# A change to a kernel

A Trainium2 kernel in raw Bass. Each change is traced through the code before it is run; then its result is given, and at the end why.

## The inputs

From the reference program:

~~~python
D_MODEL = 1024
BATCH = 1
SEQ = 256
DEPTH = 2
N_MIXERS = 2
RET_QK_DIM = 256
RET_HEADS = D_MODEL // RET_QK_DIM
RET_V_DIM = 2 * RET_QK_DIM
RET_QK = RET_HEADS * RET_QK_DIM
RET_V = RET_HEADS * RET_V_DIM
RET_CHUNK = 128
ROPE_BASE = 10000.0
DILATED_PAIRS = ((128, 1), (512, 4), (2048, 16))
ATT_GROUPS = 3
ATT_HEAD_DIM = 64
ATT_HEADS = D_MODEL // ATT_HEAD_DIM
ATT_GROUP_W = ATT_HEADS * ATT_HEAD_DIM
BAND_BLOCK = 128
NUM_BUCKETS = 32
MAX_DISTANCE = 2048
D_FF = ((8 * D_MODEL + 3 * 256 - 1) // (3 * 256)) * 256
DEEPNORM_ALPHA = (2 * DEPTH) ** 0.25
DEEPNORM_BETA = (8 * DEPTH) ** -0.25
LN_EPS = 1e-5
GN_EPS = 1e-5
D_MIX = D_MODEL
ATT_HEADS_2 = 8
ATT_HD = 64
D_ATT = ATT_HEADS_2 * ATT_HD
D_CONV = 256
CONV_GROUPS = 4
CONV_K = 31
D_RNN = 256
RNN_BLOCKS = 4
RNN_BD = D_RNN // RNN_BLOCKS
RNN_CONV_K = 4
RG_C = 8.0
Q_BLOCK = 128
EPS = 1e-6
Q0, Q1 = 0, D_ATT
K0, K1 = Q1, Q1 + D_ATT
V0, V1 = K1, K1 + D_ATT
F0, F1 = V1, V1 + ATT_HEADS_2
R0, R1 = C1, C1 + D_RNN
def setup_inputs(seed=0):
    out = dict(first_inputs(seed))
    for name, value in second_inputs(seed + 1).items():
        if name != "x":
            out[name + "_2"] = value
    return out
def setup_inputs(seed=0):
    import zlib
    import numpy as np
    out = dict(_drawn_inputs(seed))
    spreads = {}
    factors = {'rel_bias': 2.99,
     'norm1_g_2': 4.299,
     'conv_dw_b_2': 11.632,
     'conv_ln_g_2': 42.876,
     'conv_ln_b_2': 44.051,
     'rg_conv_b_2': 2.8,
     'rg_b_r_2': 24.07,
     'rg_b_i_2': 8.0,
     'norm2_g_2': 29.693,
     'final_g_2': 35.296}
    for name, (base, spread) in spreads.items():
        noise = np.random.default_rng([zlib.crc32(name.encode()), seed]).standard_normal(out[name].shape)
        drawn = base * np.exp(spread * noise) if base else spread * noise
        out[name] = __import__('jax').numpy.asarray(drawn.astype(out[name].dtype))
    for name, factor in factors.items():
        out[name] = (out[name] * factor).astype(out[name].dtype)
    return out
~~~

## The kernel

This version passes the check below. Parts that the changes do not touch are left out, as marked.

~~~python
from contextlib import ExitStack
import numpy as np
import concourse.bass as bass
from concourse import mybir
F32 = mybir.dt.float32
F32R = mybir.dt.float32r
U32 = mybir.dt.uint32
ACT = mybir.ActivationFunctionType
ALU = mybir.AluOpType
AX = mybir.AxisListType.X
P = 128
T = 256
D = 1024
DB = D // P
TILE = 1024
NC_T = T // P
RH, RQ, RV = 4, 256, 512
RVB = RH * RV // P
FF = 2816
FU = FF // P // 2
G3, AH, HD = 3, 16, 64
# ... lines 22 to 36 left out
RET_V, RET_QK, RET_G, RET_O = 16, 16, 32, 48
FFN_TILES = 6 * FU
ATT_TILES = 80
# ... lines 40 to 42 left out
START = {"ret": 0, "ffn0": 64, "att": 64 + FFN_TILES, "ffn1": 64 + FFN_TILES + ATT_TILES}
# ... lines 44 to 46 left out
EV = {"ret": 0, "ffn0": 32, "att": 32 + 4 * FU, "ffn1": 32 + 4 * FU + 48}
EV["b0"] = EV["ffn1"] + 4 * FU
EV["b1"] = EV["b0"] + 161
B_FIRST, B_VALUES, B_REST = [0, 5, 6, 1, 3, 2, 4], 17, [9, 13, 10, 14, 11, 15, 12, 16, 7, 8]
# ... lines 51 to 62 left out
def build(nc, stream, x_in, consts, ret_c, att_c, vecs, rg_w, keys, scratch, out):
    with ExitStack() as ctx:
        def sb(name, cols, dt=F32):
            return ctx.enter_context(nc.sbuf_tensor(name, [P, *cols], dt))
        def sem(name):
# ... lines 68 to 74 stand in the diff
        wl = [low[:, i, :, :] for i in range(4)]
        wh = [sb(f"wh{i}", [DB, P], F32R) for i in range(4)]
        mh, ml = sb("mh", [4, T], F32R), sb("ml", [4, T], F32R)
        cst = sb("cst", [NCONST])
        vec = sb("vec", [NVEC])
        pickT = sb("pickT", [3, T])
        picks = sb("picks", [2240])
        rate = sb("rate", [4])
        head_rows = sb("head_rows", [H2], F32R)
        ident_r, tri_r, decay_r = mh[:, 0, 0:P], mh[:, 0, P:T], ml[:, 0, :]
        unused = picks[:, 2239:2240]
        ps = ctx.enter_context(nc.psum_tensor("ps", [P, 8, 512], F32))
        ps_a, ps_t, ps_x = ps[:, 0:4, :], ps[:, 4:6, :], ps[:, 6:8, :]
        acc = ps_a.rearrange("p a (b t) -> p (a b) t", b=2)
        def ar(off, *shape):
            n = int(np.prod(shape))
            v = arena[:, off:off + n]
            if len(shape) == 2:
                v = v.rearrange("p (a b) -> p a b", a=shape[0])
            elif len(shape) == 3:
                v = v.rearrange("p (a b c) -> p a b c", a=shape[0], b=shape[1])
            elif len(shape) == 4:
                v = v.rearrange("p (a b c d) -> p a b c d", a=shape[0], b=shape[1], c=shape[2])
            return v
# ... lines 99 to 111 left out
        qk, vt, sg = ar(12288, 16, T), ar(16384, NC_T, RH * RV), ar(20480, RVB, T)
# ... lines 113 to 115 left out
        fg, fu, fm = ar(8192, 2, 512), ar(9216, 2, 512), ar(10240, 2, 512)
        aq, ak, av = ar(8192, 24, T), ar(14336, 24, T), ar(20480, NC_T, G3 * D)
        ac = ar(26624, NATT)
        bv = ar(27904, G3, 384)
        bs = ar(2112, 4, G3, T)
        probs_at = [ar(29056 if n < 2 else 5184, 2, 1152)[:, n % 2, :] for n in range(4)]
        turned_at = [ar(31360, 1152), ar(27904, 1152)]
        scores_at = [[ps[:, 3 * n:3 * n + 3, :].rearrange("p a b -> p (a b)")[:, 768 * s:768 * (s + 1)].rearrange(
            "p (g j) -> p g j", g=G3) for s in range(2)] for n in range(2)]
# ... lines 125 to 130 stand in the diff
        fz = ar(11264, 6, T)
        ca, cg = ar(12800, 2, T), ar(13312, 2, T)
        cpad, cy = ar(13824, 2, T + 32), ar(14400, 2, T)
        xrp, xc = ar(14912, 2, T + 4), ar(15440, 2, T)
        gg, rr, ri = ar(15952, 2, T), ar(16464, 2, T), ar(16976, 2, T)
        la, aa, th, mu, bt, hs = (ar(17488 + 512 * i, 2, T) for i in range(6))
        csq, cstd = ar(20560, 2, T), ar(21072, 2, T)
        spw = ar(0, 8, 4)
        bd = ar(21632, 2, 2, P)
# ... lines 140 to 166 left out
        raw_ready = [sem(f"raw_ready{i}") for i in range(4)]
        w_hi, w_lo, mm_done, evac = sem("w_hi"), sem("w_lo"), sem("mm_done"), sem("evac")
        m_hi, m_lo = sem("m_hi"), sem("m_lo")
        const_in, vec_in, x_in_s, retc_in, attc_in = sem("const_in"), sem("vectors_in"), sem("x_in"), sem("retc_in"), sem("attc_in")
        x_turned, x_hi, x_lo = sem("x_turned"), sem("x_hi"), sem("x_lo")
        v_rows = [sem(f"value_rows{c}") for c in range(NC_T)]
        dve_step, act_step = sem("dve_step"), sem("act_step")
        n_acc0, n_row, n_mu, n_zc, n_std, n_by, n_turned, n_hi, n_lo, n_up = (
            sem(f"norm_{s}") for s in "first_chunk residual mean centred std diagonal turned "
            "hi lo updated".split())
        rows_in_vec, rows_copied, rows_stored, ln_in = (
            sem(f"norm_rows_{s}") for s in "turned copied stored loaded".split())
        rope_mm, rope_done = sem("rope_mm"), sem("rope_done")
# ... lines 180 to 185 stand in the diff
        a_s, a_b, a_m1, a_m, a_e, a_p, a_t, a_tc, a_o, a_oc, a_hi, a_lo = (
            sem(f"att_{s}") for s in "scores biased max1 max exp probs turned turned_copied out out_copied hi lo".split())
        z_done, cum_done = sem("forget_z"), sem("forget_cum")
        z_abs, z_ln = sem("forget_abs"), sem("forget_ln")
        cv_y, cv_mean, cv_cen, cv_sq, cv_var, cv_std, cv_n, cv_o = (
            sem(f"conv_{s}") for s in "y mean centred squares var std normed out".split())
        bd_in, xc_done, rg_mm, rg_sig, rg_la, rg_exp, rg_m2, rg_mult, rg_o = (
            sem(s) for s in "bd_in rnn_x rnn_mm rnn_sigmoid rnn_log_a rnn_exp rnn_m2 rnn_mult rnn_out".split())
        sp_abs, sp_exp = sem("rate_abs"), sem("rate_exp")
        mask_in, rows_in = sem("mask_rounded"), sem("head_rows_in")
        cv_hi, cv_lo, rg_hi, rg_lo = sem("conv_hi"), sem("conv_lo"), sem("rnn_hi"), sem("rnn_lo")
        k_in, p_s, p_sc, pick_step, p_exp, p_e, p_t, p_tc = (
            sem(s) for s in "keys_in peer_scores peer_scores_copied peer_pick_step peer_exp "
            "peer_picked peer_turned peer_turned_copied".split())
        g_hot, g_gated = sem("peer_onehots"), sem("peer_gated_rows")
        g_mm, g_mul = sem("peer_gates"), sem("peer_weighted")
        g_put, g_late = sem("peer_gates_put"), sem("peer_late_weighted")
        o_ready, o_stored = sem("out_ready"), sem("out_stored")
# ... lines 204 to 209 left out
        split_before = [8 * sum(j not in (3, 8) for j in range(k)) for k in range(10)]
# ... lines 211 to 217 left out
        def _(sp):
# ... lines 219 to 236 left out
            def one_by_one(first, sources):
                for b, g in enumerate(sources, first):
                    sp.wait_ge(mm_done, b - 3)
                    load(b % 4, g)
                    rows_behind(b)
            def in_order(first, end):
                a, z = (first + 3) // 4, end // 4
                one_by_one(first, range(first, 4 * a))
                with sp.Fori(a, z) as i:
                    for s in range(4):
                        sp.wait_ge(mm_done, i * 4 + (s - 3))
                        load(s, i * 4 + s)
                one_by_one(4 * z, range(4 * z, end))
            def in_parts(first, parts):
                for b, (g, part) in enumerate(parts, first):
                    if b >= 4:
                        sp.wait_ge(mm_done, b - 3)
# ... lines 254 to 282 left out
        def _(pool):
# ... lines 284 to 296 left out
            pool.wait_ge(n_lo, split_before[1])
# ... lines 298 to 306 left out
            for k in range(2):
                pool.wait_ge(n_lo, split_before[5 + 2 * k])
                pool.dma_start(bd, rg_w[k]).then_inc(bd_in, 16)
                pool.wait_ge(n_lo, split_before[6 + 2 * k])
# ... lines 311 to 318 left out
        def _(act):
# ... lines 320 to 325 left out
            def hi(b, i=None, body=0):
                if i is None and b >= TILES:
                    return
                n = 0 if i is None else i
                act.wait_ge(raw_ready[b % 4], 16 * (b // 4 + 1) + n * (4 * body))
                if b >= 4:
                    act.wait_ge(mm_done, (b - 3) + n * body)
                A(wh[b % 4][:, :, :], raw[:, b % 4, :].rearrange("p (a b) -> p a b", a=DB), ACT.Copy) \
                    .then_inc(w_hi, 1)
            def evacuate(g, e, dst, func=ACT.Copy, i=None, body=0, ebody=0, scale=1.0, bias=None,
                         src=None, rows=P, back=False):
                n = 0 if i is None else i
                act.wait_ge(mm_done, g + 1 + n * body)
                src = ps_t[0:rows, e % 2, 0:T] if src is None else src
                if back:
                    src = src.rearrange("p (c t) -> p c t", c=NC_T)[:, :, ::-1]
                    dst = dst.rearrange("p (c t) -> p c t", c=NC_T)
                kw = {} if bias is None else {"bias": bias}
                A(dst, src, func, scale=scale, **kw).then_inc(evac, 1)
            def run(g0, e0, count, dst, **kw):
                func = kw.get("func", ACT.Copy)
                with act.Fori(0, count // 4) as i:
                    if func != ACT.Copy:
                        A(unused, ones[:, 0:1], func)
# ... lines 350 to 355 stand in the diff
                    if m % 4 == 3:
                        n = m // 4
                        act.wait_ge(mm_done, g0 + m + 1)
                        A(dst[:, 0, 512 * n:512 * (n + 1)], ps_a[:, 2 * ((n0 + n) % 2), :], ACT.Copy) \
                            .then_inc(v_rows[0], 1)
            def one(ap, n):
                return ap[:, bass.ds(n, 1), :].rearrange("p a b -> p (a b)")
            def pair_hi(src, u, i=None, step=0, tile=0, body=0):
                n = 0 if i is None else i
                if tile:
                    act.wait_ge(mm_done, tile + n * body)
                s = 2 * (u % 2)
                A(mh[:, s:s + 2, :], src, ACT.Copy).then_inc(m_hi, 1)
            def norm(k, nxt=None):
                kind, source, gain, bias = NORMS[k]
                eps = V_EPS1 if kind == "ln" else V_EPS2
                A(unused, ones[:, 0:1], ACT.Sqrt)
                for c in range(NC_T):
                    if kind == "ln":
                        act.wait_ge(n_mu, 2 * ln_before[k] + c + 1)
                    elif source is None:
                        act.wait_ge(n_up, 2 * ln_before[k - 1] + c + 1)
                    else:
                        act.wait_ge(n_row, row_before[k] + c + 1)
                    centre = {"bias": nst[:, c, 1:2]} if kind == "ln" else {}
                    link(A(squares, xr[:, c, :], ACT.Square, accum_out=nst[:, c, 2:3], **centre))
                    A(nst[:, c, 3:4], nst[:, c, 2:3], ACT.Sqrt, bias=vec[:, eps:eps + 1], scale=1.0 / D) \
                        .then_inc(n_std, 1)
                    if nxt is not None:
                        hi(nxt + c)
                if k in (3, 8):
                    return
                for b in range(DB):
                    act.wait_ge(n_turned, split_before[k] + b + 1)
                    if kind == "ln":
                        A(xh[:, b, :], zT[b], ACT.Identity, bias=vec[:, bias + b:bias + b + 1]).then_inc(n_hi, 1)
                    else:
                        A(xh[:, b, :], zT[b], ACT.Copy, scale=vec[:, gain + b:gain + b + 1]).then_inc(n_hi, 1)
# ... lines 394 to 396 left out
            for g in range(4):
                act.wait_ge(x_turned, g + 1)
                A(xh[:, 2 * g:2 * g + 2, :], acc[:, 2 * g:2 * g + 2, :], ACT.Copy).then_inc(x_hi, 1)
            act.wait_ge(rows_in_vec, 1)
            A(vec_rows[0:104, :], ps_x[0:104, 0, 0:P], ACT.Copy).then_inc(rows_copied, 1)
            act.wait_ge(sp_abs, 1)
            A(spw[:, 2, :], spw[:, 1, :], ACT.Exp, scale=-1.0).then_inc(sp_exp, 1)
            for m in range(16):
                hi(m + 2)
                if m % 4 == 3:
                    h = m // 4
                    v = vt[:, 0, RV * h:RV * (h + 1)]
                    act.wait_ge(mm_done, m + 1)
                    link(A(v, ps_a[:, 2 * (h % 2), :], ACT.Copy, accum_out=nst[:, 0, 0:1]))
# ... lines 411 to 417 stand in the diff
                    act.wait_ge(r_var, h)
                A(rsq, acc[:, 4 * (h % 2):4 * (h % 2) + 4, :], ACT.Square).then_inc(r_sq, 1)
            def ret_std(h):
                act.wait_ge(r_var, h + 1)
                A(rstat[:, h % 2, 0, :], ps_x[:, 1, 0:T], ACT.Sqrt, bias=vec[:, V_EPS1:V_EPS1 + 1],
# ... lines 423 to 429 stand in the diff
                    ret_std(n // 3 - 1)
                if n == 6:
# ... lines 432 to 434 left out
            for j in range(12):
                hi(RET_O + j + 2)
# ... lines 437 to 440 left out
            for j in range(12, 14):
                hi(RET_O + j + 2)
            norm(0, START["ffn0"])
            def ffn(k):
                name = f"ffn{k}"
                g0, e0, u0 = START[name], EV[name], PAIR[name]
# ... lines 447 to 454 stand in the diff
                    pair_hi(fm[:, u % 2, :].rearrange("p (a t) -> p a t", a=2), u0 + u, i, 2, tile, 12)
                a_tiles(g0, e0, 0)
                pair(0, g0)
                with act.Fori(0, (FU - 1) // 2) as i:
                    A(unused, ones[:, 0:1], ACT.Silu)
                    for v in range(2):
                        b = g0 + 4 + 6 * v
                        a_tiles(b, e0 + 4 + 4 * v, v + 1, i)
                        hi(b + 4 + 2, i, 12)
                        pair(v + 1, b, i)
                        hi(b + 5 + 2, i, 12)
            ffn(0)
            norm(1, START["att"])
            g0, e0 = START["att"], EV["att"]
# ... lines 469 to 478 stand in the diff
                    act.wait_ge(b_vec, 1)
                    for g in range(G3):
                        A(bv[0:AH, g, :], ps_a[0:AH, g, 0:384], ACT.Copy).then_inc(b_vecc, 1)
# ... lines 482 to 491 left out
            def turned(h):
                dst = turned_at[h % 2]
                act.wait_ge(a_t, h + 1)
                A(dst[:, 0:512], ps[:, turn_bank(h), :], ACT.Copy).then_inc(a_tc, 1)
                A(dst[:, 512:1024], ps[:, 6, :], ACT.Copy).then_inc(a_tc, 1)
                A(dst[:, 1024:1152], ps[:, 7, 0:P], ACT.Copy).then_inc(a_tc, 1)
            def outs(p):
                act.wait_ge(a_o, 2 * p + 2)
                A(ao[:, p, :].rearrange("p (c t) -> p c t", c=NC_T),
                  ps[:, 7, T:2 * T].rearrange("p (c t) -> p c t", c=NC_T)[:, :, ::-1], ACT.Copy).then_inc(a_oc, 2)
            def outs_hi(p):
                act.wait_ge(a_oc, 2 * p + 2)
                A((mh if p < 4 else xh)[:, p, :], ao[:, p, :], ACT.Copy).then_inc(a_hi, 1)
# ... lines 505 to 546 left out
            for k in range(2):
# ... lines 548 to 566 left out
                def turned2(h):
                    act.wait_ge(a_t, n0 + h + 1)
                    A(p2T[h % 2], ps_x[:, 0, 0:384], ACT.Copy).then_inc(a_tc, 1)
                def out2(j):
                    act.wait_ge(a_o, n0 + 2 * j + 2)
                    A(o2[:, j, :], ps_x[:, 1, 0:T], ACT.Copy).then_inc(a_oc, 2)
                def heads_hi(j):
                    act.wait_ge(a_oc, n0 + 2 * j + 2)
                    A((mh[:, 1 + j, :] if j < 3 else xh[:, 3, :]), o2[:, j, :], ACT.Copy).then_inc(a_hi, 1)
                for p in range(27):
                    hi(g0 + p + 2)
                    if p < 7 or 11 <= p < 21:
                        dst, func, kw = dsts[B_FIRST[p] if p < 7 else B_REST[p - 11]]
                        evacuate(g0 + p, e0 + (p if p < 7 else p - 4), dst, func, **kw)
                    j = (p - 13) // 2
                    if p == 1:
                        A(ident_r, ident, ACT.Copy).then_inc(mask_in, 1)
                        A(tri_r, tri, ACT.Copy).then_inc(mask_in, 1)
# ... lines 585 to 595 left out
                    elif p == 8:
                        act.wait_ge(rg_la, k + 1)
                        A(aa, la, ACT.Exp).then_inc(rg_exp, 1)
                        A(th, la, ACT.Tanh, scale=-1.0).then_inc(rg_exp, 1)
                    elif p == 10:
                        act.wait_ge(mm_done, g0 + 11)
                        A(v2[:, 0, :], ps_a[:, 2, :], ACT.Copy).then_inc(v_rows[0], 1)
                    elif 13 <= p < 23 and p % 2:
# ... lines 604 to 611 left out
                        else:
                            act.wait_ge(rg_o, k + 1)
                            A(xh[:, 6:8, :], o2[:, 6:8, :], ACT.Copy).then_inc(rg_hi, 1)
# ... lines 615 to 623 left out
                    elif p == 24:
                        act.wait_ge(cv_var, k + 1)
                        A(cstd[:, 0, :], ps_t[:, 1, 0:T], ACT.Sqrt, bias=vec[:, V_EPS2:V_EPS2 + 1],
                          scale=1.0 / 256).then_inc(cv_std, 1)
                    elif p == 25:
# ... lines 629 to 634 left out
                        A(xh[:, 4:6, :], o2[:, 4:6, :], ACT.Copy).then_inc(cv_hi, 1)
# ... lines 636 to 662 left out
                for c in range(NC_T):
                    A(pickT[:, 0:3, c * P:(c + 1) * P], ps_x[:, c, 0:384].rearrange("p (a b) -> p a b", a=3),
                      ACT.Copy).then_inc(p_tc, 1)
# ... lines 666 to 668 left out
                def gate_rows(n):
# ... lines 670 to 672 left out
                    for j in range(4):
                        t = 4 * n + j
                        ins = A(gated[n % 3][:, j, :], oh[n % 2][:, j, :].bitcast(F32), ACT.Copy,
                                scale=gT[:, t:t + 1])
                    ins.then_inc(g_gated, 1)
                def late_hidden(n):
                    g, m, known = gu + U_FREE + n, U_FREE + n, min(4 * n, T)
                    act.wait_ge(mm_done, g + 1)
# ... lines 681 to 687 left out
                    ins.then_inc(evac, 1)
                def put_gates(n):
                    first = U_FREE + n + 1
                    act.wait_ge(g_mm, U_STEPS * k + n + 1)
                    A(hid[:, first:NK, 4 * n:4 * n + 4],
                      ps_a[:, n % 4, :].rearrange("p (t m) -> p m t", t=4)[:, first:NK, :], ACT.Copy).then_inc(g_put, 1)
# ... lines 694 to 718 left out
        def _(dve):
# ... lines 720 to 726 left out
            def lo(b, i=None, body=0):
                if i is None and b >= TILES:
                    return
                n = 0 if i is None else i
# ... lines 731 to 740 stand in the diff
                s = 2 * (u % 2)
                V.tensor_tensor(ml[:, s:s + 2, :], src, mh[:, s:s + 2, :].bitcast(F32), ALU.subtract) \
                    .then_inc(m_lo, 1)
            def residual(k, c):
                ln = NORMS[k][0] == "ln"
                total = {"accum_out": nst[:, c, 0:1]} if ln else {}
                return V.scalar_tensor_tensor(out=xr_halves[:, c, :, :], in0=xr_halves[:, c, :, :],
                                              scalar=ALPHA if ln else 1.0, in1=acc_rows[:, c, :, :],
                                              op0=ALU.mult, op1=ALU.add, **total)
            def norm(k, nxt=None):
                kind, source, gain, bias = NORMS[k]
                ln, split = kind == "ln", k not in (3, 8)
                def chunk_row(c):
                    if source == "acc":
                        if c == 0:
                            dve.wait_ge(n_acc0, acc_before[k] + 1)
                        else:
                            dve.wait_ge(mm_done, acc_tiles(k))
# ... lines 759 to 762 left out
                def centred(c):
# ... lines 764 to 766 left out
                    V.scalar_tensor_tensor(out=zc[:, c, :], in0=xr[:, c, :], scalar=nst[:, c, 1:2],
                                           in1=ln_rows[:, 0, :], op0=ALU.add, op1=ALU.mult).then_inc(n_zc, 1)
# ... lines 769 to 773 left out
                def updated(c):
                    V.scalar_tensor_tensor(out=xr[:, c, :], in0=zc[:, c, :], scalar=nst[:, c, 4:5],
                                           in1=ln_rows[:, 1, :], op0=ALU.mult, op1=ALU.add).then_inc(n_up, 1)
# ... lines 777 to 800 left out
                for b in range(DB):
                    dve.wait_ge(n_hi, split_before[k] + b + 1)
                    if ln:
                        V.scalar_tensor_tensor(out=xl[:, b, :], in0=zT[b], scalar=vec[:, bias + b:bias + b + 1],
                                               in1=xh[:, b, :].bitcast(F32), op0=ALU.add, op1=ALU.subtract) \
                            .then_inc(n_lo, 1)
                    else:
                        V.scalar_tensor_tensor(out=xl[:, b, :], in0=zT[b], scalar=vec[:, gain + b:gain + b + 1],
                                               in1=xh[:, b, :].bitcast(F32), op0=ALU.mult, op1=ALU.subtract) \
                            .then_inc(n_lo, 1)
                if ln:
                    lo(nxt + 1)
                    for c in range(NC_T):
                        lo(nxt + 2 + c)
                        updated(c)
            lo(0)
            lo(1)
            dve.wait_ge(const_in, 16)
            dve.wait_ge(vec_in, 16)
            V.tensor_tensor(head_rows[:, :], ident[:, 0:H2], ident[:, 32:32 + H2], ALU.add).then_inc(rows_in, 1)
# ... lines 821 to 823 left out
            for g in range(4):
                dve.wait_ge(x_hi, g + 1)
                b = slice(2 * g, 2 * g + 2)
                V.tensor_tensor(xl[:, b, :], acc[:, b, :], xh[:, b, :].bitcast(F32), ALU.subtract).then_inc(x_lo, 1)
# ... lines 828 to 840 left out
            def values(g0, n0, count, dst):
                for m in range(count):
                    lo(g0 + m + 2)
                    if m % 4 == 3:
                        n = m // 4
                        dve.wait_ge(mm_done, g0 + m + 1)
                        V.tensor_copy(dst[:, 1, 512 * n:512 * (n + 1)], ps_a[:, 2 * ((n0 + n) % 2) + 1, :]) \
                            .then_inc(v_rows[1], 1)
            for m in range(16):
                lo(m + 2)
                if m % 4 == 3:
                    h = m // 4
                    v, bank = vt[:, 1, RV * h:RV * (h + 1)], ps_a[:, 2 * (h % 2) + 1, :]
                    dve.wait_ge(mm_done, m + 1)
                    link(V.tensor_reduce(nst[:, 1, 0:1], bank, AX, ALU.add))
                    link(V.tensor_scalar(nst[:, 1, 1:2], nst[:, 1, 0:1], -1.0 / RV, None, ALU.mult))
                    V.tensor_scalar(v, bank, nst[:, 1, 1:2], None, ALU.add).then_inc(v_rows[1], 1)
# ... lines 858 to 861 left out
            def rope(b):
# ... lines 863 to 866 left out
                V.tensor_tensor(pair, t1, t2, ALU.add).then_inc(rope_done, 1)
# ... lines 868 to 874 left out
            def ret_recip(h):
                dve.wait_ge(r_std, h + 1)
# ... lines 877 to 883 stand in the diff
                yh = ry[:, 4 * h:4 * h + 4, :]
                dve.wait_ge(r_yg, h + 1)
                V.tensor_tensor(yh, yh, rstat[:, h % 2, 1, :].unsqueeze(1).to_broadcast([P, 4, T]), ALU.mult) \
# ... lines 887 to 896 stand in the diff
                    ret_decay(n // 3)
                if n == 4:
# ... lines 899 to 916 left out
                    ret_recip(3)
                elif n == 14:
# ... lines 919 to 925 stand in the diff
                lo(RET_O + j + 2)
                if j % 2:
                    u = j // 2 + 2
                    pair_lo(ry[:, 2 * u:2 * u + 2, :], u)
            for j in range(12, 14):
                lo(RET_O + j + 2)
            norm(0, START["ffn0"])
# ... lines 933 to 946 stand in the diff
                    for v in range(2):
# ... lines 948 to 953 stand in the diff
                        lo(b + 5 + 2, i, 12)
# ... lines 955 to 962 stand in the diff
                for c, v in enumerate(views):
                    link(V.tensor_reduce(st[:, s, c:c + 1], v, AX, ALU.max), wait=(c == 1))
# ... lines 965 to 980 left out
            def att_max0(h):
                s, probs = h % 2, probs_at[h % 4]
                dve.wait_ge(a_s, h + 1)
                V.tensor_tensor_reduce(out=probs[:, 768:1152].rearrange("p (g j) -> p g j", g=G3),
# ... lines 985 to 987 left out
                                       op0=ALU.add, op1=ALU.max, accum_out=ast[:, s, 1:2]).then_inc(a_b, 1)
# ... lines 989 to 993 left out
            def outs_lo(p):
                dve.wait_ge(a_hi, p + 1)
                high, low = (mh, ml) if p < 4 else (xh, xl)
                V.tensor_tensor(low[:, p, :], ao[:, p, :], high[:, p, :].bitcast(F32), ALU.subtract).then_inc(a_lo, 1)
# ... lines 998 to 1003 stand in the diff
                    elif i == 2:
                        att_max0(h)
# ... lines 1006 to 1021 left out
            att_scale(15)
            lo(g0 + 77)
            outs_lo(6)
            lo(g0 + 78)
            lo(g0 + 79)
            outs_lo(7)
            norm(2, START["ffn1"])
            ffn(1)
            norm(3)
            norm(4, START["b0"])
            for k in range(2):
                g0, e0 = START[f"b{k}"], EV[f"b{k}"]
                link(V.memset(cpad[:, :, 0:32], 0.0), wait=False)
# ... lines 1035 to 1053 left out
                def conv_in(b):
                    dve.wait_ge(evac, e0 + 5 + 2 * b)
# ... lines 1056 to 1077 left out
                def heads_lo(j):
                    dve.wait_ge(a_hi, DB + 4 * k + j + 1)
                    high, low = (mh[:, 1 + j, :], ml[:, 1 + j, :]) if j < 3 else (xh[:, 3, :], xl[:, 3, :])
                    V.tensor_tensor(low, o2[:, j, :], high.bitcast(F32), ALU.subtract).then_inc(a_lo, 1)
                def mixed_lo(hi_done, lo_done, first):
                    dve.wait_ge(hi_done, k + 1)
                    b = slice(first, first + 2)
                    V.tensor_tensor(xl[:, b, :], o2[:, b, :], xh[:, b, :].bitcast(F32), ALU.subtract).then_inc(lo_done, 1)
                lo(g0 + 2)
                dve.wait_ge(evac, e0 + 1)
# ... lines 1088 to 1092 left out
                dve.wait_ge(evac, e0 + 3)
# ... lines 1094 to 1123 left out
                dve.wait_ge(mm_done, g0 + 11)
# ... lines 1125 to 1182 left out
                def count(ins):
# ... lines 1184 to 1303 left out
                def weigh(n):
                    known = U_FREE + n + 1
                    dve.wait_ge(g_mm, U_STEPS * k + n + 1)
                    dve.wait_ge(evac, e0 + 33 + known)
# ... lines 1308 to 1311 left out
                def late_weigh(n):
                    dve.wait_ge(evac, e0 + 33 + U_FREE + n + 1)
# ... lines 1314 to 1339 left out
        def _(pe):
            M = nc.tensor.matmul
# ... lines 1342 to 1346 left out
            def wait_tile(b, i, body):
                pe.wait_ge(w_lo, b + 1 + (0 if i is None else i * body))
            def wait_free(e, i, ebody):
                if e >= 2:
                    pe.wait_ge(evac, e - 1 + (0 if i is None else i * ebody))
            def tile_a(b, e, i=None, body=0, ebody=0, norm=None):
                wait_tile(b, i, body)
                wait_free(e, i, ebody)
                for c in range(DB):
                    if norm is not None:
                        pe.wait_ge(n_lo, split_before[norm] + c + 1)
# ... lines 1358 to 1363 stand in the diff
                s = 2 * (u % 2) + j
                for c in range(NC_T):
                    t = slice(c * P, (c + 1) * P)
                    for h in range(2):
                        ins = passes(ps_a[:, 2 * c + h, :], (mh[:, s, t], ml[:, s, t]),
                                     (wh[b % 4][:, 4 * h:4 * h + 4, :].rearrange("p a b -> p (a b)"),
                                      wl[b % 4][:, 4 * h:4 * h + 4, :].rearrange("p a b -> p (a b)")),
                                     first, last, skip=True)
                ins.then_inc(mm_done, 1)
            def last_pair(b, u):
# ... lines 1374 to 1386 left out
                ins.then_inc(mm_done, 2)
            def out_part(b, first, h, part, mixed, wait_part):
# ... lines 1389 to 1397 left out
                ins.then_inc(mm_done, 1)
            def last_parts(b, part, mixed, wait_part):
# ... lines 1400 to 1410 left out
                ins.then_inc(mm_done, 2)
            def run(tile, g0, e0, count):
                with pe.Fori(0, count // 4) as i:
                    for j in range(4):
                        tile(g0 + j, e0 + j, i, 4, 4)
            def values(g0, n0, count):
                for m in range(count):
# ... lines 1418 to 1430 left out
                    ins.then_inc(mm_done, 1)
# ... lines 1432 to 1434 left out
            def norm(k):
                kind = NORMS[k][0]
                src = zc if kind == "ln" else xr
                for c in range(NC_T):
                    pe.wait_ge(n_by, split_before[k] // 4 + c + 1)
                    if kind == "ln":
                        pe.wait_ge(n_zc, 2 * ln_before[k] + c + 1)
                    for b in range(DB):
                        if c == 1 and b >= 6:
                            pe.wait_ge(n_lo, split_before[k] + b - 5)
                        ins = M(zT[b][:, c * P:(c + 1) * P], src[:, c, b * P:(b + 1) * P], by_rstd[:, c, :],
                                start=True, stop=True)
                        if c == 1:
                            ins.then_inc(n_turned, 1)
# ... lines 1449 to 1459 left out
            def rope(b):
                pe.wait_ge(evac, 2 * b + 2)
# ... lines 1462 to 1467 left out
            def ret_scores(h):
# ... lines 1469 to 1472 left out
                for j in range(2):
                    dst = ps_x[:, 0, 0:T] if j == 0 else ps_x[:, 0, T:T + P]
# ... lines 1475 to 1478 left out
            def ret_values(h):
# ... lines 1480 to 1485 left out
                for b in range(4):
                    c0 = h * RV + b * P
                    dst = acc[:, 4 * (h % 2) + b, :]
                    M(dst, vt[:, 0, c0:c0 + P], sd[:, h % 2, 0:T], start=True, stop=False)
                    ins = M(dst[:, P:T], vt[:, 1, c0:c0 + P], sd[:, h % 2, T:T + P], start=False, stop=True)
                ins.then_inc(r_y, 1)
            def ret_var(h):
                pe.wait_ge(r_sq, h + 1)
                if h:
                    pe.wait_ge(r_std, h)
                for b in range(4):
# ... lines 1497 to 1507 stand in the diff
                    ret_var(n // 3 - 1)
                elif n in (3, 6, 9, 11):
# ... lines 1510 to 1518 left out
            with pe.Fori(0, 2) as i:
                for j in range(4):
                    tile_b(RET_O + 4 + j, 2 + j // 2, j % 2, i=i, body=4, ustep=2)
# ... lines 1522 to 1524 left out
            norm(0)
            def ffn(k):
# ... lines 1527 to 1544 stand in the diff
            ffn(0)
# ... lines 1546 to 1552 stand in the diff
                        ins = M(ps_a[0:AH, g, 0:384], ac[0:33, G3 * 384 + g * AH:G3 * 384 + (g + 1) * AH],
                                ac[0:33, g * 384:(g + 1) * 384], start=True, stop=True)
                    ins.then_inc(b_vec, 1)
            pe.wait_ge(b_vecc, G3)
# ... lines 1557 to 1562 stand in the diff
                    all_values(10)
                for n in range(3):
                    for s in range(2):
# ... lines 1566 to 1569 left out
                        ins = M(scores_at[p == DB - 1][s][:, g, :], aq[r:r + HD, m, P:T], ak[r:r + HD, m, :],
# ... lines 1571 to 1584 left out
            def att_turn(h):
# ... lines 1586 to 1589 left out
                for g in range(2):
                    dst = ps[:, turn_bank(h), g * T:(g + 1) * T]
# ... lines 1592 to 1603 left out
            def att_values(p):
# ... lines 1605 to 1610 left out
                for g in range(G3):
                    for s in range(2):
                        c0, o = g * D + (2 * p + s) * HD, 768 + g * P
                        ins = M(ps[64 * s:64 * s + HD, 7, T + P:2 * T], av[:, 1, c0:c0 + HD],
                                turned_at[s][:, o:o + P], start=False, stop=(g == 2), skip_group_check=True)
                        if g == 2:
                            ins.then_inc(a_o, 1)
            def att_mixed(d):
                return (mh[:, d, :], ml[:, d, :]) if d < 4 else (xh[:, d, :], xl[:, d, :])
            def att_part(part):
                pe.wait_ge(a_lo, 2 * part + 2)
            def att_out(j):
                part, h = ATT_OUT[j]
# ... lines 1624 to 1630 stand in the diff
                        att_scores1(p - 1)
                    elif i == 1 and p > 1:
                        att_values(p - 2)
# ... lines 1634 to 1639 left out
            pe.wait_ge(evac, e0 + 48)
# ... lines 1641 to 1657 left out
            for k in range(2):
# ... lines 1659 to 1667 left out
                def att2_scores(j):
# ... lines 1669 to 1675 left out
                    pe.wait_ge(evac, e0 + 9 + 2 * j)
# ... lines 1677 to 1697 left out
                def att2_out(j):
# ... lines 1699 to 1707 left out
                    for s in range(2):
                        h = 2 * j + s
                        M(ps_x[64 * s:64 * s + HD, 1, P:T], v2[:, 1, h * HD:(h + 1) * HD], p2T[s][:, T:T + P],
                          start=False, stop=True, skip_group_check=True).then_inc(a_o, 1)
                def value_part(b, part):
# ... lines 1713 to 1719 left out
                    ins.then_inc(mm_done, 1)
# ... lines 1721 to 1727 left out
                def b_part(part):
                    if part < 2:
                        pe.wait_ge(a_lo, DB + 4 * k + 2 * part + 2)
# ... lines 1731 to 1934 left out
~~~

## The check

Each version is built for the chip and then run in the instruction-level simulator with its race detector on. The run must end, and the outputs must be finite and agree with the reference within bounds. A version can fail by a data race, a semaphore race, a deadlock, NaN or inf, wrong values, a read of memory that it has not written, or a refusal by the build. The simulator fills memory that was never written with NaN and refuses most reads of bytes that still belong to an earlier tile.

## Change 1, to the kernel above

~~~diff
--- before.py
+++ after.py
@@ -68,7 +68,8 @@
             return ctx.enter_context(nc.semaphore(name))
         arena = sb("arena", [32768])
         xr = sb("xr", [NC_T, D])
-        xh, xl = sb("xh", [DB, T], F32R), sb("xl", [DB, T], F32R)
+        xs = sb("xs", [2, DB, T], F32R)
+        xh, xl = xs[:, 0, :, :], xs[:, 1, :, :]
         with nc.sbuf_tensor("raw", [P, 4, TILE], F32) as raw:
             pass
         low = sb("wl", [4, DB, P], F32R)
@@ -125,6 +126,7 @@
         scores0_bank = [(0, 1), (4, 1)]
         def turn_bank(h):
             return 3 if h < AH - 3 else 1 if h == AH - 3 else 5
+        sums = ar(7552, 2, T)
         ao = ar(0, DB, T)
         ast = ar(2048, 2, 8)
         q2, k2, v2 = ar(8192, 4, T), ar(9216, 4, T), ar(10240, NC_T, 512)
@@ -180,6 +182,7 @@
         r_s, r_sd, r_y, r_yg, r_sq, r_var, r_std, r_out = (
             sem(f"ret_{s}") for s in "scores decayed y gated squares var std out".split())
         f_mid = sem("ffn_mid")
+        silu_done, q_scaled = sem("silu_of_sums_done"), sem("att_queries_scaled")
         b_vec, b_vecc, b_store = sem("bias_vec"), sem("bias_vec_copied"), sem("bias_stored")
         b_in = [sem(f"bias_in{n}") for n in range(4)]
         a_shared, a_s1 = sem("att_scores_bank_shared"), sem("att_scores1")
@@ -350,6 +353,9 @@
                     for j in range(4):
                         hi(g0 + j + 2, i, 4)
                         evacuate(g0 + j, e0 + j, dst(i * 4 + j), i=i, body=4, **kw)
+            def silu_of_sum(e, n, dst, i=None, body=0):
+                act.wait_ge(evac, e + 1 + (0 if i is None else i * body))
+                A(dst, sums[:, n % 2, :], ACT.Silu).then_inc(silu_done, 1)
             def values(g0, n0, count, dst):
                 for m in range(count):
                     hi(g0 + m + 2)
@@ -411,7 +417,9 @@
                     link(A(nst[:, 0, 1:2], nst[:, 0, 0:1], ACT.Copy, scale=-1.0 / RV))
                     A(v, v, ACT.Identity, bias=nst[:, 0, 1:2]).then_inc(v_rows[0], 1)
                     act.wait_ge(v_rows[0], h + 1)
-            run(RET_QK, 0, 16, lambda n: one(qk, n))
+            with act.Fori(0, 4) as i:
+                for j in range(4):
+                    hi(RET_QK + j + 2, i, 4)
             def ret_square(h):
                 act.wait_ge(r_y, h + 1)
                 if h:
@@ -423,7 +431,7 @@
                   scale=1.0 / RV).then_inc(r_std, 1)
             for n in range(16):
                 hi(RET_G + n + 2)
-                evacuate(RET_G + n, 16 + n, sg[:, n, :], ACT.Silu)
+                silu_of_sum(16 + n, n, sg[:, n, :])
                 if n in (3, 6, 9, 11):
                     ret_square((n - 1) // 3)
                 elif n in (4, 7, 10, 12):
@@ -447,8 +455,8 @@
                 def a_tiles(g, e, u, i=None):
                     for j in range(4):
                         hi(g + j + 2, i, 12)
-                        dst = (fg if j < 2 else fu)[:, u % 2, (j % 2) * T:(j % 2 + 1) * T]
-                        evacuate(g + j, e + j, dst, ACT.Silu if j < 2 else ACT.Copy, i=i, body=12)
+                        if j < 2:
+                            silu_of_sum(e + j, j, fg[:, u % 2, j * T:(j + 1) * T], i, 8)
                 def pair(u, tile, i=None):
                     n = 0 if i is None else i
                     act.wait_ge(f_mid, FU * k + u + 1 + n * 2)
@@ -469,10 +477,11 @@
             def att_tile(p, i):
                 g, m = g0 + (24 + 6 * p if p else 0) + i, 8 * (i // 2) + p
                 hi(g + 2)
-                if i % 2:
-                    evacuate(g, e0 + 6 * p + i, ak[:, m, :])
-                else:
-                    evacuate(g, e0 + 6 * p + i, aq[:, m, :], scale=HD ** -0.5, back=True)
+                if i % 2 == 0:
+                    act.wait_ge(evac, e0 + 6 * p + i + 1)
+                    A(aq[:, m, :].rearrange("p (c t) -> p c t", c=NC_T),
+                      sums[:, i // 2 % 2, :].rearrange("p (c t) -> p c t", c=NC_T)[:, :, ::-1],
+                      ACT.Copy, scale=HD ** -0.5).then_inc(q_scaled, 1)
             for i in range(6):
                 att_tile(0, i)
                 if i == 3:
@@ -731,10 +740,9 @@
                 dve.wait_ge(w_hi, b + 1 + n * body)
                 V.tensor_tensor(wl[b % 4][:, :, :], raw[:, b % 4, :].rearrange("p (a b) -> p a b", a=DB),
                                 wh[b % 4][:, :, :].bitcast(F32), ALU.subtract).then_inc(w_lo, 1)
-            def run(g0, count):
-                with dve.Fori(0, count // 4) as i:
-                    for j in range(4):
-                        lo(g0 + j + 2, i, 4)
+            def sum_halves(g, e, dst, i=None, body=0):
+                dve.wait_ge(mm_done, g + 1 + (0 if i is None else i * body))
+                V.tensor_reduce(dst, ps_t[:, e % 2, :].rearrange("p (a t) -> p t a", a=2), AX, ALU.add).then_inc(evac, 1)
             def pair_lo(src, u, i=None, step=0):
                 n = 0 if i is None else i
                 dve.wait_ge(m_hi, u + 1 + n * step)
@@ -877,7 +885,7 @@
                 link(V.reciprocal(rstat[:, h % 2, 1, :], rstat[:, h % 2, 0, :]))
             def ret_gate(h):
                 dve.wait_ge(r_y, h + 1)
-                dve.wait_ge(evac, 16 + 4 * h + 4)
+                dve.wait_ge(silu_done, 4 * h + 4)
                 V.tensor_tensor(ry[:, 4 * h:4 * h + 4, :], acc[:, 4 * (h % 2):4 * (h % 2) + 4, :],
                                 sg[:, 4 * h:4 * h + 4, :], ALU.mult).then_inc(r_yg, 1)
             def ret_scale(h):
@@ -887,10 +895,14 @@
                     .then_inc(r_out, 1)
             for n in range(16):
                 lo(RET_QK + n + 2)
+                sum_halves(RET_QK + n, n, qk[:, n, :])
                 if n >= 2 and n % 2 == 0:
                     rope(n // 2 - 1)
             for n in range(16):
                 lo(RET_G + n + 2)
+                if n >= 2:
+                    dve.wait_ge(silu_done, n - 1)
+                sum_halves(RET_G + n, 16 + n, sums[:, n % 2, :])
                 if n == 0:
                     rope(7)
                 elif n in (2, 5, 8, 10):
@@ -919,7 +931,7 @@
                     y3 = ry[:, 12:16, :]
                     V.tensor_tensor(y3, acc[:, 4:8, :], rstat[:, 1, 1, :].unsqueeze(1).to_broadcast([P, 4, T]),
                                     ALU.mult).then_inc(r_yg, 1)
-            dve.wait_ge(evac, 32)
+            dve.wait_ge(silu_done, 16)
             dve.wait_ge(r_yg, RH)
             V.tensor_tensor(y3, y3, sg[:, 12:16, :], ALU.mult).then_inc(r_out, 1)
             for j in range(12):
@@ -933,14 +945,25 @@
             def ffn(k):
                 name = f"ffn{k}"
                 g0, e0, u0 = START[name], EV[name], PAIR[name]
+                silus = 16 + 2 * FU * k
+                def a_sums(g, e, u, j, i=None):
+                    n = 0 if i is None else i
+                    if j < 2:
+                        dve.wait_ge(silu_done, silus + 2 * u + n * 4)
+                        sum_halves(g + j, e + j, sums[:, j, :], i, 12)
+                    else:
+                        sum_halves(g + j, e + j, fu[:, u % 2, (j - 2) * T:(j - 1) * T], i, 12)
                 def mid(u, e, i=None):
                     n = 0 if i is None else i
                     dve.wait_ge(evac, e + n * 8)
+                    dve.wait_ge(silu_done, silus + 2 * u + 2 + n * 4)
                     V.tensor_tensor(fm[:, u % 2, :], fg[:, u % 2, :], fu[:, u % 2, :], ALU.mult).then_inc(f_mid, 1)
                 def rest(u, i=None):
                     pair_lo(fm[:, u % 2, :].rearrange("p (a t) -> p a t", a=2), u0 + u, i, 2)
-                for j in range(2, 4):
-                    lo(g0 + j + 2)
+                for j in range(4):
+                    if j >= 2:
+                        lo(g0 + j + 2)
+                    a_sums(g0, e0, 0, j)
                 mid(0, e0 + 4)
                 rest(0)
                 with dve.Fori(0, (FU - 1) // 2) as i:
@@ -948,6 +971,7 @@
                         b = g0 + 4 + 6 * v
                         for j in range(4):
                             lo(b + j + 2, i, 12)
+                            a_sums(b, e0 + 4 + 4 * v, v + 1, j, i)
                         mid(v + 1, e0 + 8 + 4 * v, i)
                         lo(b + 4 + 2, i, 12)
                         rest(v + 1, i)
@@ -955,8 +979,19 @@
             ffn(0)
             norm(1, START["att"])
             g0, e0 = START["att"], EV["att"]
-            for i in range(2, 6):
-                lo(g0 + i + 2)
+            def qk_sum(p, i):
+                g, e, m = g0 + (24 + 6 * p if p else 0) + i, e0 + 6 * p + i, 8 * (i // 2) + p
+                if i % 2:
+                    sum_halves(g, e, ak[:, m, :])
+                else:
+                    n = 3 * p + i // 2
+                    if n >= 2:
+                        dve.wait_ge(q_scaled, n - 1)
+                    sum_halves(g, e, sums[:, i // 2 % 2, :])
+            for i in range(6):
+                if i >= 2:
+                    lo(g0 + i + 2)
+                qk_sum(0, i)
             values(g0 + 6, 4, 24, av)
             def softmax_max(n, s, st, views):
                 dve.wait_ge(a_s, n + 1)
@@ -998,6 +1033,7 @@
             for p in range(1, DB):
                 for i in range(6):
                     lo(g0 + 24 + 6 * p + i + 2)
+                    qk_sum(p, i)
                     h = 2 * (p - 1)
                     if i < 2:
                         att_max1(h + i)
@@ -1358,6 +1394,17 @@
                     ins = passes(ps_t[:, e % 2, 0:T], (wh[b % 4][:, c, :], wl[b % 4][:, c, :]),
                                  (xh[:, c, :], xl[:, c, :]), c == 0, c == DB - 1)
                 ins.then_inc(mm_done, 1)
+            def tile_sums(b, e, i=None, body=0, ebody=0, norm=None):
+                wait_tile(b, i, body)
+                wait_free(e, i, ebody)
+                halves = ps_t[:, e % 2, :].rearrange("p (a t) -> p a t", a=2)
+                for c in range(DB):
+                    if norm is not None:
+                        pe.wait_ge(n_lo, split_before[norm] + c + 1)
+                    M(halves, wh[b % 4][:, c, :], xs[:, :, c, :], start=(c == 0), stop=False, skip_group_check=True)
+                    ins = M(ps_t[:, e % 2, 0:T], wl[b % 4][:, c, :], xh[:, c, :], start=False, stop=(c == DB - 1),
+                            skip_group_check=True)
+                ins.then_inc(mm_done, 1)
             def tile_b(b, u, j, first=False, last=False, i=None, body=0, ustep=0):
                 wait_tile(b, i, body)
                 pe.wait_ge(m_lo, u + 1 + (0 if i is None else i * ustep))
@@ -1497,11 +1544,11 @@
                     ins = M(ps_x[:, 1, 0:T], ones, rsq[:, b, :], start=(b == 0), stop=(b == 3))
                 ins.then_inc(r_var, 1)
             for n in range(16):
-                tile_a(RET_QK + n, n)
+                tile_sums(RET_QK + n, n)
                 if n >= 2 and n % 2 == 0:
                     rope(n // 2 - 1)
             for n in range(16):
-                tile_a(RET_G + n, 16 + n)
+                tile_sums(RET_G + n, 16 + n)
                 if n == 0:
                     rope(7)
                 if n in (4, 7, 10, 12):
@@ -1527,18 +1574,18 @@
                 name = f"ffn{k}"
                 g0, e0, u0 = START[name], EV[name], PAIR[name]
                 for j in range(4):
-                    tile_a(g0 + j, e0 + j, norm=2 * k if j == 0 else None)
+                    tile_sums(g0 + j, e0 + j, norm=2 * k if j == 0 else None)
                 for v in range(2):
                     b = g0 + 4 + 6 * v
                     for j in range(4):
-                        tile_a(b + j, e0 + 4 + 4 * v + j)
+                        tile_sums(b + j, e0 + 4 + 4 * v + j)
                     for j in range(2):
                         tile_b(b + 4 + j, u0 + v, j, first=(v == 0 and j == 0))
                 with pe.Fori(0, (FU - 1) // 2 - 1) as i:
                     for v in range(2):
                         b = g0 + 16 + 6 * v
                         for j in range(4):
-                            tile_a(b + j, e0 + 12 + 4 * v + j, i, 12, 8)
+                            tile_sums(b + j, e0 + 12 + 4 * v + j, i, 12, 8)
                         for j in range(2):
                             tile_b(b + 4 + j, u0 + 2 + v, j, i=i, body=12, ustep=2)
                 last_pair(g0 + FFN_TILES - 2, u0 + FU - 1)
@@ -1546,7 +1593,7 @@
             norm(1)
             g0, e0 = START["att"], EV["att"]
             for i in range(6):
-                tile_a(g0 + i, e0 + i, norm=1 if i == 0 else None)
+                tile_sums(g0 + i, e0 + i, norm=1 if i == 0 else None)
                 if i == 2:
                     pe.wait_ge(attc_in, 16)
                     for g in range(G3):
@@ -1557,6 +1604,7 @@
             values(g0 + 6, 4, 24)
             def att_scores1(p):
                 pe.wait_ge(evac, e0 + 6 * p + 6)
+                pe.wait_ge(q_scaled, 3 * p + 3)
                 if p:
                     pe.wait_ge(a_m, 2 * p)
                 else:
@@ -1624,7 +1672,7 @@
                 out_part(g0 + 72 + j, part == 0, h, part, att_mixed, att_part)
             for p in range(1, DB):
                 for i in range(6):
-                    tile_a(g0 + 24 + 6 * p + i, e0 + 6 * p + i)
+                    tile_sums(g0 + 24 + 6 * p + i, e0 + 6 * p + i)
                     if i == 0:
                         if p > 1:
                             att_turn(2 * p - 3)
~~~

### Trace

1. Hunks in order.
- `xh`, `xl` become the two halves of one F32R tensor `xs` of the same total size.
- `sums = ar(7552, 2, T)`: arena words 7552 to 8063.
- New semaphores `silu_done` and `q_scaled`.
- ACT: `silu_of_sum` waits on `evac`, reads `sums`, increments `silu_done`.
- ACT: the RET_QK `run` becomes `hi` only; RET_G and the ffn gates use `silu_of_sum`; the attention query is scaled from `sums` and increments `q_scaled`; the `fu` and `ak` evacuations go.
- DVE: `run` is removed; `sum_halves` reduces bank `ps_t[:, e % 2]` and increments `evac`; `ret_gate`, the `y3` step and `mid` wait on `silu_done`; `a_sums` and `qk_sum` are new.
- PE: `tile_sums` writes all 512 columns of bank 4 or 5 and replaces `tile_a` in ret, ffn and att; `att_scores1` waits on `q_scaled`.

2. Does `sums` overlap live data? It ends at 8064, below `fg` and `aq` at 8192. `probs_at[2]` and `[3]` cover 5184 to 5184 + 2304 = 7488, and `bs` covers 2112 to 5184. The offsets of `ry`, `sd`, `rsq`, `rstat`, `zc` and `squares` are left out. No printed buffer collides.

3. Matmul flags and operands. `xs[:, :, c, :]` streams 2 × 256 = 512 columns, one bank. At c = 0 `start=True` clears the bank's written bits and writes all 512 columns, so every later matmul adds, as the Trainium skill's "PSUM — Partial Sum Buffer" states. Columns 0:256 hold wh·xh + wl·xh, columns 256:512 hold wh·xl, and `"p (a t) -> p t a"` adds them. The body of `passes` is left out. The reduce has one PSUM input and an SBUF output, which is legal on DVE.

4. Bank reuse. `wait_free(e)` waits `evac >= e - 1`, the reduce of tile e - 2 from the same bank. DVE now makes one increment per tile in order: 16 + 16 for ret, 4 + 5 × 8 = 44 = 4·FU per ffn, 8 × 6 = 48 for att, which agrees with `EV`. Whether `rope` or the ret helpers use the upper half of banks 4 and 5 is partly left out; the printed destinations are `ps_x` and `acc`.

5. RET_QK and RET_G. PE `rope(b)` waits `evac >= 2b + 2`, given by DVE `sum_halves` n = 2b + 1, issued before DVE's `rope(b)` at n = 2b + 2. In RET_G, DVE n waits `silu_done >= n - 1`, the Silu of n - 2, which read the same slot. ACT n waits `evac >= 17 + n`. At n = 0, `hi(34)` needs `mm_done >= 31`, which PE's tile 30 gives. At n = 15, DVE waits 14 and ACT waits 32. ACT issues `hi(n + 2)` before Silu n, and DVE's `lo(n + 2)` needs only that. `ret_gate(h)` waits 4h + 4, the Silu of `sg[4h + 3]`. No cycle appears among the printed lines.

6. ffn counts. `silus` is 16 for k = 0 and 38 for k = 1; 16 + 2 × 11 = 38 agrees. Unit U = u + 2i waits `silus + 2U`, both Silus of unit U - 1: 16 at U = 0, 18 at U = 1, 36 at U = 10. `mid` waits `silus + 2U + 2`, the unit's own Silus, and `evac >= e0 + 4U + 4`, its own `fu` reduces. ACT waits `e0 + 4 + 4v + j + 1 + 8i`, the matching reduce. Overwrite of `fg[U % 2]`: ACT's `pair(U - 2)` waited `f_mid` for `mid(U - 2)` earlier in its stream. Overwrite of `fu[U % 2]` on DVE: `rest(U - 2)` waited `m_hi`, which follows that `f_mid`. Both hazards close.

7. Attention query slots. The DVE wait uses `n = 3 * p + i // 2`, but the slot is `i // 2 % 2`. The slots therefore run 0, 1, 0 for each p, not n % 2:
- p = 0: n = 0, 1, 2 use slots 0, 1, 0.
- p = 1: n = 3, 4, 5 use slots 0, 1, 0.
- p = 7: n = 21, 22, 23 use slots 0, 1, 0.
At n = 2 the wait `q_scaled >= 1` covers the read of n = 0, slot 0. At n = 3 the slot is 0, last read by ACT at n = 2, which needs `q_scaled >= 3`. The line `dve.wait_ge(q_scaled, n - 1)` waits only for 2. Does another wait close the gap?

8. The case p = 1, i = 0. Between `qk_sum(0, 5)` and `qk_sum(1, 0)` DVE runs `values(g0 + 6, 4, 24, av)`. ACT issues, for p = 0, `hi(g0 + 6)` and the query copy at i = 4, then `hi(g0 + 7)` at i = 5. DVE's `lo(g0 + 8)` waits on `w_hi` from a later ACT instruction than the copy of n = 2. The same PSUM page states that the ScalarE queue is strict FIFO. PE also waits in `att_scores1(0)` for `q_scaled >= 3`. This trip is covered, given in-order completion on ACT.

9. The case p = 2, i = 0, n = 6, slot 0, last read by ACT at p = 1, i = 4 (n = 5, needing `q_scaled >= 6`); the wait gives 5. With g = g0 + 24 + 6p, ACT's order is `hi(g0 + 36)` and the copy at (1, 4), `hi(g0 + 37)` at (1, 5), `hi(g0 + 38)` at (2, 0). DVE at (2, 0) first runs `lo(g0 + 38)`, waiting `w_hi >= g0 + 39`, an increment by an ACT instruction issued two tiles after the copy. The page gives FIFO order for the queue, and the Trainium skill's "ScalarE: Activation LUTs" says back-to-back activations overlap by about 93 ns, so an instruction several places later finishes after the copy has read `sums`. The write is ordered behind the read through `w_hi`. For p = 7 the same holds through `lo(g0 + 68)`. The mismatch of step 7 closes on this line, if the detector credits ACT's order.

10. Other slots in attention. At i = 2, slot 1, n = 3p + 1 waits 3p, which covers n = 3p - 2. At i = 4, n = 3p + 2 waits 3p + 1, which covers n = 3p. The first writes at n = 0 and 1 follow ffn(0)'s last `mid`, which waited `silu_done >= 38`. ffn(1) at U = 0 waits only 38, but the last query copy precedes `att_scores1(7)`, the output tiles and `norm(2)`, and tile g0 waits on `n_lo`.

11. Scores. `att_scores1(p)` waits `evac >= e0 + 6p + 6` for `ak` and `q_scaled >= 3p + 3` for `aq`. ACT reaches (p, 4) before anything needing those scores, since PE issues them at (p + 1, 0).

12. Removed waits. ACT's `evacuate` waited `mm_done >= g + 1`; ACT now waits on `evac` only on some tiles. `hi` keeps its own `mm_done >= b - 3`, and `pair_hi` keeps `mm_done >= tile`. The ACT attention loop with `turned` and `outs`, and the PSUM banks 4 and 5 shared through `scores_at[1]`, `scores0_bank` and `turn_bank`, apply near the end; PE waits `evac >= e0 + 48` there. Those lines are left out. New neighbours on DVE: `rope` reads `qk` behind PE's rope, itself behind `evac`.

13. Weighing. No printed line gives a certain fault. The riskiest access is the write of `sums[:, 0]` at i = 0 for p ≥ 2, whose own wait is one short and which is closed by `lo`'s `dve.wait_ge(w_hi, b + 1 + n * body)`. A race report there, or from an unseen overlap, remains possible. The forecast is a pass.

Verdict before the run: it passes the check (chance of passing: 62 in 100).

### Result

The version deadlocked.

~~~text
DeadlockException: Deadlock detected!
simulate(): machine quiescent with 40 timeline(s) still parked — deadlock:
  core 0 I-1041: parked on SemWait { wait: SyncWait { sync_type: semaphore, id: 107, ant_name: Some("evac"), wait_mode: sem_ge_imm, wait_value: Some(33), wait_reg: None }, receive_overhead_ns: 8 }
  core 0 I-11195: parked on SemWait { wait: SyncWait { sync_type: semaphore, id: 107, ant_name: Some("evac"), wait_mode: sem_ge_imm, wait_value: Some(33), wait_reg: None }, receive_overhead_ns: 29 }
~~~

## Trying a fix

Both printed waits ask for `evac >= 33`, that is, for the first reduce of ffn0, where `EV["ffn0"]` is 32. They fit ACT's `silu_of_sum(32, 0, ...)` and PE's `wait_free(34)`; the other parked timelines are not shown. DVE should make that increment in `a_sums(g0, e0, 0, 0)`, but first `norm(0, START["ffn0"])` runs `lo(nxt + 2 + c)`. At c = 1 this is `lo(g0 + 3)`, which waits for `w_hi >= g0 + 4`. ACT issues `hi(g0 + 3)` at j = 1, behind the Silu of j = 0, which the change made wait for DVE instead of `mm_done`. That closes the cycle. The reduce of the first tile has to precede `lo(g0 + 3)`. `norm(1)` before `att_tile(0, 0)` and `norm(2)` before ffn1 hold the same cycle, so moving that one `lo` out of `norm` mends all three.

~~~diff
--- before.py
+++ after.py
@@ -820,5 +820,6 @@
                     lo(nxt + 1)
                     for c in range(NC_T):
-                        lo(nxt + 2 + c)
+                        if c == 0:
+                            lo(nxt + 2)
                         updated(c)
             lo(0)
@@ -962,5 +963,5 @@
                     pair_lo(fm[:, u % 2, :].rearrange("p (a t) -> p a t", a=2), u0 + u, i, 2)
                 for j in range(4):
-                    if j >= 2:
+                    if j >= 1:
                         lo(g0 + j + 2)
                     a_sums(g0, e0, 0, j)
@@ -990,5 +991,5 @@
                     sum_halves(g, e, sums[:, i // 2 % 2, :])
             for i in range(6):
-                if i >= 2:
+                if i >= 1:
                     lo(g0 + i + 2)
                 qk_sum(0, i)
~~~

DVE now needs only `hi(g0 + 2)` before the first reduce, and ACT issues that ahead of the first Silu or query copy. `lo(g0 + 3)` follows the reduce, as in the later units, and each `lo` still runs once and in order, so the `w_lo` counts stand. The main risk is a fault that the deadlock hid: the attention loop's left-out softmax order, now tied to `qk_sum`, or the short `q_scaled` wait, which leans on ACT's order. A pass is likelier than not. Chance of passing: 73 in 100.

The patched version passed the check.

The run bears out the cause: the deadlock is gone and the check passes; the patched version was not run on a chip. The patch cures the wait cycle and keeps the whole change. It gives up the split of `lo(g0 + 3)` between the two `updated` calls.

The messages show only the wait at ffn0; the cycles at `norm(1)` and `norm(2)` are read from the code, and the two reorders, for ffn and attention, were not tested apart. That only `norm(0)` to `norm(2)` run this tail, so that no `lo` is lost, rests on `NORMS`, which is left out; the pass fits it. "DVE now needs only `hi(g0 + 2)`" is too narrow: `sum_halves` also waits `mm_done >= g0 + 1`.

## Why change 1 failed

The rule comes from the code: each engine passes its waits in program order, so a wait must not depend on an instruction queued behind it or behind a wait that depends on it.

In the passing kernel ACT's `evacuate` waited on `mm_done`, which needed nothing later on DVE, and made the `evac` increment itself.

A chip would hang too: the Trainium skill's "Debugging Trainium Hangs" names unsatisfiable semaphore waits as a cause.

The trace in hindsight. No step visited the tail of DVE's `norm`. Step 6 ran the loop formula, "ACT waits `e0 + 4 + 4v + j + 1 + 8i`, the matching reduce", and gave no such wait for the first unit. It assumed that DVE can reach that reduce. Step 12 noted "ACT now waits on `evac` only on some tiles" without asking which `hi` calls now stand behind those waits. The printed `lo(nxt + 2 + c)`, and `lo(g0 + j + 2)` starting at j = 2, show how far DVE must split weights ahead before its first reduce. Step 13's "No printed line gives a certain fault" is false.

The counts of steps 4 and 6 hold, but they say nothing of whether the first reduce is reached. The `q_scaled` wait of step 7 is still one short at i = 0 for p ≥ 1 in the patched version, so the order there rests on `w_hi` and on ACT's order. PE's wait in `att_scores1(0)`, which step 8 adds, comes after the tile that `qk_sum(1, 0)` reduces, so it does not order that write. Step 9 inferred completion order on ACT from the 93 ns overlap, and step 8 assumed it; a measured overlap is a timing, not a guarantee of order, and the simulator pass does not settle this for the chip.

To carry over. When an increment moves to another engine in raw Bass, list every wait that engine passes before each new increment, including prefetch waits in the preceding phase such as `lo(nxt + 2 + c)`. Check that none is fed, directly or through other waits, by an instruction queued behind a wait for that increment.
